# A change to a kernel

A Trainium2 kernel in Tile for eight cores. Each change is traced through the code before it is run; then its result is given, and at the end why.

## The inputs

From the reference program:

~~~python
D_MODEL = 1024
BATCH = 1
SEQ = 1024
DEPTH = 1
MEM_LEN = 256
RMS_EPS = 1e-6
SB_HEADS = 16
SB_HEAD_DIM = 64
SB_WIDTH = SB_HEADS * SB_HEAD_DIM
SB_BLOCK = 128
SSM_EXPAND = 2
SSM_INNER = SSM_EXPAND * D_MODEL
SSM_HEAD_DIM = 64
SSM_HEADS = SSM_INNER // SSM_HEAD_DIM
SSM_GROUPS = 4
SSM_STATE = 128
SSM_CONV = 4
SSM_CHUNK = 128
SSM_CONV_DIM = SSM_INNER + 2 * SSM_GROUPS * SSM_STATE
XA_HEADS = 4
XA_HEAD_DIM = D_MODEL // XA_HEADS
FFN_HIDDEN = ((8 * D_MODEL + 767) // 768) * 256
IN_SIZES = (SB_WIDTH, SB_WIDTH, SB_WIDTH, SSM_INNER, SSM_CONV_DIM, SSM_HEADS, D_MODEL, D_MODEL)
IN_WIDTH = 3 * SB_WIDTH + SSM_INNER + SSM_CONV_DIM + SSM_HEADS + 2 * D_MODEL
kernel_name = "hybrid_stickbreak_ssd_gated_block"
~~~

The reference program's inputs, by name, type and shape, before any split over the cores:

~~~text
x: bfloat16 [1, 1024, 1024]
mem: bfloat16 [1, 256, 1024]
g_pre_mix: bfloat16 [1, 1024]
w_in: bfloat16 [1, 1024, 10272]
conv_w: bfloat16 [1, 4, 3072]
conv_b: bfloat16 [1, 3072]
dt_bias: bfloat16 [1, 32]
a_log: bfloat16 [1, 32]
d_skip: bfloat16 [1, 32]
g_ssm_norm: bfloat16 [1, 2048]
w_br_att: bfloat16 [1, 1024, 1024]
w_br_ssm: bfloat16 [1, 2048, 1024]
w_mix_out: bfloat16 [1, 1024, 1024]
g_post_mix: bfloat16 [1, 1024]
g_pre_xa: bfloat16 [1, 1024]
g_mem: bfloat16 [1, 1024]
w_xq: bfloat16 [1, 1024, 1024]
w_xkv: bfloat16 [1, 1024, 2048]
w_xo: bfloat16 [1, 1024, 1024]
g_post_xa: bfloat16 [1, 1024]
g_pre_ffn: bfloat16 [1, 1024]
w_gu: bfloat16 [1, 1024, 5632]
w_down: bfloat16 [1, 2816, 1024]
g_post_ffn: bfloat16 [1, 1024]
~~~

## The kernel

This version passes the check below. Parts that the changes do not touch are left out, as marked.

~~~python
from concourse import mybir
import concourse.bass as bass
from concourse.libnrt import PhysicalAddress
from concourse.replica_groups import get_dma_mask_from_physical, logical_to_physical_core_id
from contextlib import ExitStack
BF = mybir.dt.bfloat16
HF = mybir.dt.float16
F32 = mybir.dt.float32
AF = mybir.ActivationFunctionType
ALU = mybir.AluOpType
AX = mybir.AxisListType
GROUPS = [list(range(8))]
EPS = 1e-6
def input_shard_spec():
    ax = ("core_a", "core_b", "hbm")
    return {"dt_bias": (None, ax), "a_log": (None, ax), "d_skip": (None, ax)}
def kernel(tc, ins, outs):
    nc = tc.nc
    with ExitStack() as es:
        _body(nc, tc, ins, outs, es)
def _body(nc, tc, ins, outs, es):
    A = lambda k: ins[k]
    x_d, mem_d, w_in = A("x"), A("mem"), A("w_in")
    pid = nc.sync.partition_id()
    act, dve, pool_e, pe = nc.scalar, nc.vector, nc.gpsimd, nc.tensor
    cst = es.enter_context(tc.sbuf_pool(name="cst", bufs=1))
    wp = es.enter_context(tc.sbuf_pool(name="wp", bufs=10))
    ps = es.enter_context(tc.psum_pool(name="ps", bufs=1))
    def big(dt=F32, name="big"):
        return ps.tile([128, 1024], dt, name=name, tag="big", bufs=2)
    def mm(dt=F32, name="mm"):
        return ps.tile([128, 512], dt, name=name, tag="mm", bufs=3)
    def wtile(shape, dt=BF, name="w"):
        return wp.tile(shape, dt, name=name, tag="w")
    def kxn(ap2d):
        return ap2d.rearrange("(k p) c -> p k c", p=128)
    def const(shape, dt, name):
        return cst.tile(shape, dt, name=name)
    def after(inst, prior):
        tc.add_manual_dep(inst.ins, prior.ins.name, mybir.DependencyInfo(mybir.DependencyClass.NoSync, mybir.DependencyReason.DATA), reason="order")
# ... lines 41 to 49 left out
    def row_load(name, src_row, n):
        t = const([128, n], BF, name)
        dma(out=t[:], in_=src_row.to_broadcast([128, n]))
        return t
    def wcols(t, lo, n, off):
        dma(out=t[:, :, lo:lo + n], in_=kxn(w_in[0, :, bass.ds(off, n)]))
    wqk = wtile([128, 8, 256], name="wqk")
# ... lines 57 to 71 left out
    onesf = const([128, 128], F32, "onesf")
    pool_e.memset(onesf[:], 1.0)
    ident = const([128, 128], HF, "ident")
    pool_e.affine_select(out=ident[:], in_=onesf[:], pattern=[[-1, 128]], compare_op=ALU.is_equal, fill=0.0, base=0, channel_multiplier=1)
    identb = const([128, 128], BF, "identb")
    pool_e.affine_select(out=identb[:], in_=onesf[:], pattern=[[-1, 128]], compare_op=ALU.is_equal, fill=0.0, base=0, channel_multiplier=1)
    ones = const([128, 128], HF, "ones")
    dve.memset(ones[:], 1.0)
    def keep_busy(n, lhsT):
        for _ in range(n):
            p = ps.tile([128, 512], F32, name="idle", tag="acc", bufs=1)
            pe.matmul(out=p[:], lhsT=lhsT, rhs=ones[:].unsqueeze(1).to_broadcast([128, 4, 128]), start=True, stop=True)
    keep_busy(9, ones[:])
    mhalf = const([128, 8], F32, "mhalf")
    dve.memset(mhalf[:], -0.5)
    warm = const([128, 8], F32, "warm")
    act.activation(out=warm[:], in_=mhalf[:], func=AF.Square)
    triu = const([128, 128], HF, "triu")
    pool_e.affine_select(out=triu[:], in_=onesf[:], pattern=[[1, 128]], compare_op=ALU.is_ge, fill=0.0, base=0, channel_multiplier=-1)
    nones = const([128, 128], HF, "nones")
    dve.memset(nones[:], -1.0)
    ntril = const([128, 128], HF, "ntril")
    pool_e.affine_select(out=ntril[:], in_=nones[:], pattern=[[-1, 128]], compare_op=ALU.is_ge, fill=0.0, base=0, channel_multiplier=1)
    stril = const([128, 128], HF, "stril")
    pool_e.affine_select(out=stril[:], in_=onesf[:], pattern=[[-1, 128]], compare_op=ALU.is_gt, fill=0.0, base=0, channel_multiplier=1)
    cmean = const([128, 2], BF, "cmean")
    dve.memset(cmean[:], 1.0 / 1024)
    cola = const([128, 8], F32, "cola")
    tp = mm(BF, "tprow")
    pe.transpose(out=tp[:, 0:128], in_=rowa[:], identity=identb[:])
    dve.tensor_copy(out=cola[:], in_=tp[:, 0:8])
    kvall = const([128, 8, 512], HF, "kvall")
    gat = const([128, 8, 2, 128], HF, "gat")
    yrecv = const([128, 8, 256], HF, "yrecv")
    orecv = const([128, 8, 128], HF, "orecv")
    def exchange(out_t, in_t, kind):
        with tc.collective(replica_groups=GROUPS, shared_outs=[out_t], sems=1) as cc:
            (recv,) = cc.sems
            kw = {"repeat": "R p f -> S p R f"} if kind == "ag" else {"rearrange": "R p S f -> S p R f"}
            inc = cc.remote_dma_broadcast_einops(out_t, in_t, remote_sem=recv, **kw)
            cc.wait_inc(recv, 16, acquire=[out_t])
    pows = []
    evacs = []
    def rms_pow(pool, mean, n, name):
        r = pool.tile([128, n], F32, name=name, tag="rp" + str(n), bufs=4)
        evacs.append(dve.tensor_scalar(out=r[:], in0=mean, scalar1=EPS, scalar2=None, op0=ALU.add))
        r2 = pool.tile([128, n], F32, name=name + "p", tag="rq" + str(n), bufs=4)
        pows.append(pool_e.tensor_tensor(out=r2[:], in0=r[:], in1=mhalf[:, 0:n], op=ALU.pow))
        return r2
    mx = ExitStack()
    mp = mx.enter_context(tc.sbuf_pool(name="mix", bufs=1))
    kz = mp.tile([128, 2, 1024], HF, name="kz")
    dve.memset(kz[64:128, 0, :].bitcast(F32), 0.0)
    dve.memset(kz[0:64, 1, :].bitcast(F32), 0.0)
    vz = mp.tile([128, 8, 3, 64], HF, name="vz")
    dve.memset(vz[:, :, 1, :], 0.0)
    xraw = mp.tile([128, 4, 1027], HF, name="xraw", tag="xr")
    dve.memset(xraw[:, :, 0:3], 0.0)
    hT = [wtile([128, 8, 512], HF, name=f"hT{h}") for h in range(2)]
    def stats(src, nm):
        sq = mp.tile([128, 1024], BF, name=f"sq{nm}", tag="wt", bufs=7)
        ss = mp.tile([128, 1], F32, name=f"ss{nm}", tag="ss", bufs=4)
        act.activation(out=sq[:], in_=src, func=AF.Square, scale=1.0 / 32, accum_out=ss[:])
        return rms_pow(mp, ss[:], 1, f"r{nm}")
    def scale_t(src, r2, nm):
        dr = mp.tile([128, 128], HF, name=f"dr{nm}", tag="dr", bufs=2)
        evacs.append(dve.tensor_scalar(out=dr[:], in0=ident[:], scalar1=r2[:, 0:1], scalar2=None, op0=ALU.mult))
        t = big(F32, "tpx")
        for k in range(8):
            pe.matmul(out=t[:, k * 128:(k + 1) * 128], lhsT=src[:, k * 128:(k + 1) * 128], rhs=dr[:], start=True, stop=True)
        return t
    def evac_t(t, dst, gcols):
        g = gcols.unsqueeze(2).to_broadcast([128, 8, 128])
        evacs.append(dve.tensor_tensor(out=dst, in0=t[:].rearrange("p (k t) -> p k t", k=8), in1=g, op=ALU.mult))
    def norm_transpose(src, nm, dst, gcols):
        evac_t(scale_t(src, stats(src, nm), nm), dst, gcols)
    qT = mp.tile([128, 1024], HF, name="qT")
    zsi = mp.tile([128, 8, 256], HF, name="zsi")
    dtr = mp.tile([128, 8, 4], F32, name="dtr")
    def proj_half(w, lo, j, name):
        p = mm(F32, name)
        for k in range(8):
            pe.matmul(out=p[:], lhsT=w[:, k, lo:lo + 128], rhs=hT[j][:, k, :], start=(k == 0), stop=(k == 7))
        return p
    xsrc_ = lambda n: xh[n // 4][:, n % 4, :]
    xdst_ = lambda n: hT[n // 4][:, :, (n % 4) * 128:(n % 4 + 1) * 128]
    def xtile(n):
        norm_transpose(xsrc_(n), f"x{n}", xdst_(n), cola[:])
    def proj_vz(c):
        j, i = c // 4, c % 4
        p = mm(F32, "pvz")
        for k in range(8):
            pe.matmul(out=p[:, 0:388], lhsT=hT[j][:, k, i * 128:(i + 1) * 128], rhs=wvz[:, k, :], start=(k == 0), stop=(k == 7))
        act.activation(out=vz[:, c, 0:3:2, :], in_=p[:, 0:128].rearrange("p (h f) -> p h f", h=2), func=AF.Copy)
        dve.tensor_tensor(out=dtr[:, c, :], in0=p[:, 384:388], in1=dtb[:], op=ALU.add)
        act.activation(out=zsi[:, c, :], in_=p[:, 128:384], func=AF.Copy)
    xr, xt = {}, {}
    for step, n in (("s", 0), ("s", 1), ("t", 0), ("s", 2), ("t", 1), ("e", 0), ("s", 3), ("t", 2), ("e", 1), ("t", 3), ("e", 2), ("e", 3)):
        if step == "s":
            xr[n] = stats(xsrc_(n), f"x{n}")
        elif step == "t":
            xt[n] = scale_t(xsrc_(n), xr[n], f"x{n}")
        else:
            evac_t(xt[n], xdst_(n), cola[:])
    for a, b in zip(evacs[:-1], evacs[1:]):
        after(b, a)
    memt = wtile([128, 2, 1024], name="memt")
# ... lines 179 to 187 left out
    for nm, n in (("g_mem", 8), ("g_pre_xa", 8), ("g_pre_ffn", 8), ("g_ssm_norm", 16), ("g_post_mix", 8), ("g_post_xa", 8)):
# ... lines 189 to 205 left out
    gpf = row_load("gpf", A("g_post_ffn")[0:1, :], 1024)
# ... lines 207 to 229 left out
    na = mp.tile([128, 4], F32, name="na")
    act.activation(out=na[:], in_=alog[:], func=AF.Exp)
    def scores(ch, b, off, out_t, stop):
        for h in range(2):
            pe.matmul(out=out_t[:, h * 512 + off:(h + 1) * 512], lhsT=kz[:, h, b * 128:(b + 1) * 128], rhs=qT[:, ch * 512 + off:(ch + 1) * 512], start=True, stop=stop)
    def view(t, off):
        return t[:].rearrange("p (h t) -> p h t", h=2)[:, :, off:512]
    def diag_mask(ap):
        pool_e.affine_select(out=ap, in_=ap, pattern=[[0, 2], [1, 128]], compare_op=ALU.is_gt, fill=0.0, base=0, channel_multiplier=-1)
    blocks = [(ch, b, max(0, b - 4 * ch) * 128) for ch in range(2) for b in range(4 * ch + 3, -1, -1)]
    gate = mp.tile([128, 8, 2, 128], HF, name="gate")
    bcT = mp.tile([128, 2, 1024], HF, name="bcT")
    xsT = mp.tile([128, 2, 1024], HF, name="xsT")
    L, convd = {}, {}
    def pass1(ch, b, off):
        t = big(F32, "z1")
        scores(ch, b, off, t, True)
        l = mp.tile([128, 2, 512 - off], BF, name=f"L{ch}_{b}")
        act.activation(out=l[:], in_=view(t, off), func=AF.Softplus)
        if b >= 4 * ch:
            diag_mask(l[:, :, 0:128])
        L[ch, b] = l
    def conv_half(s, j):
# ... lines 253 to 257 left out
        for k in range(4):
            tk = mp.tile([128, 1024], HF, name=f"tap{k}", tag="wt", bufs=7)
            dve.tensor_scalar(out=tk[:], in0=xraw[:, s, k:k + 1024], scalar1=cols[:, r_cw + s * 4 + k:r_cw + s * 4 + k + 1], scalar2=None, op0=ALU.mult)
            tap.append(tk)
        pool_e.tensor_tensor(out=tap[0][:], in0=tap[0][:], in1=tap[1][:], op=ALU.add)
        dve.tensor_tensor(out=tap[2][:], in0=tap[2][:], in1=tap[3][:], op=ALU.add)
        cv = mp.tile([128, 1024], HF, name=f"cv{s}", tag="wt", bufs=7)
        dve.tensor_tensor(out=cv[:], in0=tap[0][:], in1=tap[2][:], op=ALU.add)
        convd[s] = cv
    def conv_act(s):
        dst = bcT[:, s - 2, :] if s >= 2 else xsT[:, s, :]
        return act.activation(out=dst, in_=convd[s][:], func=AF.Silu, bias=cols[:, r_cb + s:r_cb + s + 1])
# ... lines 270 to 273 left out
    dt = mp.tile([128, 8, 4], F32, name="dt")
    last_sp = act.activation(out=dt[:], in_=dtr[:], func=AF.Softplus)
    kvm = mp.tile([128, 512], HF, name="kvm")
# ... lines 277 to 309 left out
    btok = mp.tile([128, 8, 128], HF, name="btok")
# ... lines 311 to 316 left out
        after(pool_e.tensor_copy(out=dcol[h * 64:(h + 1) * 64, :], in_=dskip[h * 64:(h + 1) * 64, h:4:2]), pows[-1])
    dgD = mp.tile([128, 2, 128], HF, name="dgD")
    for s in range(2):
        after(dve.tensor_scalar(out=dgD[:, s, :], in0=ident[:], scalar1=dcol[:, s:s + 1], scalar2=None, op0=ALU.mult), evacs[-1])
    xT = const([128, 8, 128], HF, "xT")
# ... lines 322 to 325 left out
    adt = mp.tile([128, 32], HF, name="adt")
# ... lines 327 to 331 left out
    ex = mp.tile([128, 96], F32, name="ex")
# ... lines 333 to 340 left out
    adtm = mp.tile([128, 32, 128], HF, name="adtm")
    for q in range(4):
        dve.tensor_tensor(out=adtm[:, q * 8:(q + 1) * 8, :], in0=stril[:].unsqueeze(1).to_broadcast([128, 8, 128]), in1=adt[:, q * 8:(q + 1) * 8].unsqueeze(2).to_broadcast([128, 8, 128]), op=ALU.mult)
    cbm = mp.tile([128, 8, 128], HF, name="cbm")
# ... lines 345 to 352 left out
    xdw = mp.tile([128, 2, 8, 256], HF, name="xdw", tag="xr")
# ... lines 354 to 362 left out
        pool_e.tensor_tensor(out=v4(xdw[:, 1, c, :]), in0=v4(xdw[:, 0, c, :]), in1=b4(dte[:, c * 4:c * 4 + 4]), op=ALU.mult)
    y = mp.tile([128, 8, 256], HF, name="y")
    prevs = [None]
    def decay(c):
        pd = mm(F32, "pd")
        for h in range(4):
            pe.matmul(out=pd[:, h * 128:(h + 1) * 128], lhsT=adtm[:, c * 4 + h, :], rhs=triu[:], start=True, stop=True)
        dk = mp.tile([128, 4, 128], HF, name="dk", tag="dk", bufs=2)
        act.activation(out=dk[:], in_=pd[:].rearrange("p (h t) -> p h t", h=4), func=AF.Exp)
        M = mp.tile([128, 4, 128], HF, name="M", tag="M", bufs=2)
        dve.tensor_tensor(out=M[:], in0=dk[:], in1=cbm[:, c, :].unsqueeze(1).to_broadcast([128, 4, 128]), op=ALU.mult)
        return M
    def chunk(c, M):
        po = mm(F32, "po")
        for s in range(2):
            pe.matmul(out=po[:, s * 128:(s + 1) * 128], lhsT=xsT[:, s, c * 128:(c + 1) * 128], rhs=dgD[:, s, :], start=True, stop=False)
            for h in (2 * s, 2 * s + 1):
                pe.matmul(out=po[:, h * 64:(h + 1) * 64], lhsT=M[:, h, :], rhs=xdw[:, 0, c, h * 64:(h + 1) * 64], start=False, stop=(h == 2 * s + 1))
        if c > 0:
            pe.matmul(out=po[:, 256:512], lhsT=bcT[:, 1, c * 128:(c + 1) * 128], rhs=prevs[0][:], start=True, stop=True)
            yo = mp.tile([128, 256], F32, name="yo", tag="yo", bufs=2)
            dve.tensor_tensor(out=v4(yo[:]), in0=v4(po[:, 256:512]), in1=b4(eac(c)), op=ALU.mult)
            yt = mp.tile([128, 256], HF, name="yt", tag="yt", bufs=2)
            dve.tensor_tensor(out=yt[:], in0=yo[:], in1=po[:, 0:256], op=ALU.add)
            dve.tensor_tensor(out=y[:, c, :], in0=yt[:], in1=zsi[:, c, :], op=ALU.mult)
        else:
            dve.tensor_tensor(out=y[:, c, :], in0=po[:, 0:256], in1=zsi[:, c, :], op=ALU.mult)
        if c < 7:
            pst = mm(F32, "pst")
            pe.matmul(out=pst[:, 0:256], lhsT=btok[:, c, :], rhs=xdw[:, 1, c, :], start=True, stop=True)
            nprev = mp.tile([128, 256], HF, name="prevh", tag="prevh", bufs=2)
            if c == 0:
                dve.tensor_copy(out=nprev[:], in_=pst[:, 0:256])
            else:
                dp = mp.tile([128, 256], F32, name="dp", tag="dp", bufs=2)
                pool_e.tensor_tensor(out=v4(dp[:]), in0=v4(prevs[0][:]), in1=b4(edc(c)), op=ALU.mult)
                dve.tensor_tensor(out=nprev[:], in0=dp[:], in1=pst[:, 0:256], op=ALU.add)
            prevs[0] = nprev
    oT = mp.tile([128, 8, 128], HF, name="oT")
    st = {}
    def block2(ch, b, off):
        top = 4 * ch + 3
        if b == top:
            st["S"] = mp.tile([128, 2, 512], BF, name="S", tag="S", bufs=1)
            st["acc"] = ps.tile([128, 512], F32, name="oacc", tag="acc", bufs=1)
            st["done"], st["pend"] = 0, []
        S, acc = st["S"], st["acc"]
        soff = off + 128 if b >= 4 * ch else 0
        t = big(F32, "z2")
        l = L[ch, b]
        scores(ch, b, off, t, False)
        for h in range(2):
            lo = h * 512
            last = soff >= 512
            pe.matmul(out=t[:, lo + off:lo + 512], lhsT=ntril[:], rhs=l[:, h, :], start=False, stop=last)
            if not last:
                pe.matmul(out=t[:, lo + soff:lo + 512], lhsT=nones[:], rhs=S[:, h, soff:512], start=False, stop=True)
        w = mp.tile([128, 2, 512], HF, name="w", tag="wt", bufs=7)
        act.activation(out=w[:, :, off:512], in_=view(t, off), func=AF.Exp)
        if b >= 4 * ch:
            diag_mask(w[:, :, off:off + 128])
        if b > 0:
            if b >= 4 * ch:
                dve.tensor_copy(out=S[:, :, off:off + 128], in_=l[:, :, 0:128])
                if off + 128 < 512:
                    dve.tensor_tensor(out=S[:, :, off + 128:512], in0=S[:, :, off + 128:512], in1=l[:, :, 128:], op=ALU.add)
            else:
                dve.tensor_tensor(out=S[:], in0=S[:], in1=l[:], op=ALU.add)
        st["pend"].append((b, off, w))
        if b <= 4 * ch:
            for bb, oo, ww in sorted(st["pend"], key=lambda e: e[1]):
                for h in range(2):
                    st["done"] += 1
                    lv = vz[:, bb].rearrange("p a f -> p (a f)")[:, h * 64:h * 64 + 128]
                    pe.matmul(out=acc[:, oo:512], lhsT=lv, rhs=ww[:, h, oo:512], start=(st["done"] == 1), stop=(st["done"] == 2 * top + 2))
            st["pend"] = []
        if b == 0:
            dve.tensor_copy(out=oT[:, ch * 4:(ch + 1) * 4, :], in_=acc[:].rearrange("p (s t) -> p s t", s=4))
    ynT = wtile([128, 16, 128], HF, name="ynT")
    def group_norm():
        ssg = mp.tile([128, 4], F32, name="ssg")
        jk = mp.tile([128, 512], BF, name="jk", tag="wt", bufs=7)
        yg = yrecv[:].rearrange("p r f -> p (r f)")
        for g in range(4):
            act.activation(out=jk[:], in_=yg[:, g * 512:(g + 1) * 512], func=AF.Square, scale=512 ** -0.5, accum_out=ssg[:, g:g + 1])
        rg = rms_pow(mp, ssg[:], 4, "rg")
        yn = yg
        for g in range(4):
            dve.tensor_scalar(out=yn[:, g * 512:(g + 1) * 512], in0=yg[:, g * 512:(g + 1) * 512], scalar1=rg[:, g:g + 1], scalar2=None, op0=ALU.mult)
            t = mm(HF, "tpy")
            for k in range(4):
                pe.transpose(out=t[:, k * 128:(k + 1) * 128], in_=yn[:, (g * 4 + k) * 128:(g * 4 + k + 1) * 128], identity=ident[:])
            gb = cols[:, w_rows["g_ssm_norm"] + g * 4:w_rows["g_ssm_norm"] + g * 4 + 4].unsqueeze(2).to_broadcast([128, 4, 128])
            dve.tensor_tensor(out=ynT[:, g * 4:(g + 1) * 4, :], in0=t[:].rearrange("p (k t) -> p k t", k=4), in1=gb, op=ALU.mult)
    M = decay(0)
    for i in range(12):
        Mn = decay(i + 1) if i + 1 < 8 else None
        if i < 8:
            chunk(i, M)
            M = Mn
        if i == 7:
            exchange(yrecv[:], y[:], "a2a")
        block2(*blocks[i])
        if i == 8:
            group_norm()
    exchange(orecv[:], oT[:], "a2a")
    mx.close()
    tp_ = es.enter_context(tc.sbuf_pool(name="tok", bufs=1, reuse_waits="tile"))
    wq = es.enter_context(tc.sbuf_pool(name="wq", bufs=4, reuse_waits="tile"))
    def wload(name, src, k0, nk, c0, ncols, second=False):
        t = wq.tile([128, nk, ncols], BF, name=name, tag="wq") if second else wtile([128, nk, ncols], name=name)
        dma(out=t[:], in_=kxn(src[0, k0 * 128:(k0 + nk) * 128, c0:c0 + ncols]))
        return t
    wss = [wload(f"wss{i}", A("w_br_ssm"), i * 4, 4, 0, 1024) for i in range(4)]
    wat = [wload(f"wat{i}", A("w_br_att"), i * 4, 4, 0, 1024) for i in range(2)]
    wmx = [wload(f"wmx{i}", A("w_mix_out"), i * 4, 4, 0, 1024) for i in range(2)]
    wxq = [wload(f"wxq{i}", A("w_xq"), i * 4, 4, 0, 1024) for i in range(2)]
    wxo = [wload(f"wxo{i}", A("w_xo"), i * 4, 4, 0, 1024, True) for i in range(2)]
    pe_last = [None]
    junk = tp_.tile([128, 512], BF, name="junk")
    def mm_cm(out_t, w_of, rhs_of, ks, m0, nm, nk):
        for m in range(nm):
            for k in ks:
                pe_last[0] = pe.matmul(out=out_t[:, m * 128:(m + 1) * 128], lhsT=w_of(k, m0 + m), rhs=rhs_of(k), start=(k == 0), stop=(k == nk - 1))
    def mm_split(w_of, rhs_of, name):
        ts = [mm(F32, name + str(h)) for h in range(2)]
        for k0 in (0, 4):
            for h in range(2):
                for m in range(4):
                    for k in range(k0, k0 + 4):
                        pe.matmul(out=ts[h][:, m * 128:(m + 1) * 128], lhsT=w_of(k, h * 4 + m), rhs=rhs_of(k), start=(k == 0 and m == 0), stop=(k == 7 and m == 3))
        return ts
    wsel = lambda w: (lambda k, m: w[k // 4][:, k % 4, m * 128:(m + 1) * 128])
    gview = lambda g, h: gat[:, h * 4:(h + 1) * 4, g, :]
    v44 = lambda ap: ap.rearrange("p (m t) -> p m t", m=4)
    ms = tp_.tile([128, 8, 128], F32, name="ms")
    mgT = tp_.tile([128, 8, 128], HF, name="mgT")
    for h in range(2):
        t = mm(F32, "pbs")
        mm_cm(t, wsel(wss), lambda k: ynT[:, k, :], range(16), h * 4, 4, 16)
        dve.tensor_tensor(out=ms[:, h * 4:(h + 1) * 4, :], in0=v44(t[:]), in1=gview(1, h), op=ALU.mult)
    for h in range(2):
        t = mm(F32, "pba")
        mm_cm(t, wsel(wat), lambda k: orecv[:, k, :], range(8), h * 4, 4, 8)
        ta = tp_.tile([128, 4, 128], F32, name="ta", tag="ta", bufs=2)
        dve.tensor_tensor(out=ta[:], in0=v44(t[:]), in1=gview(0, h), op=ALU.mult)
        dve.tensor_tensor(out=mgT[:, h * 4:(h + 1) * 4, :], in0=ta[:], in1=ms[:, h * 4:(h + 1) * 4, :], op=ALU.add)
    def token_factor(sq, name):
        p = mm(F32, name)
        for k in range(8):
            pe.matmul(out=p[:, 0:1], lhsT=sq[:, k, :], rhs=cmean[:, 0:1], start=(k == 0), stop=(k == 7))
        return rms_pow(tp_, p[:, 0:1], 1, name)
    def row_of(rr, name):
        d = tp_.tile([128, 128], HF, name=name + "d", tag="dgr", bufs=2)
        dve.tensor_scalar(out=d[:], in0=ident[:], scalar1=rr[:, 0:1], scalar2=None, op0=ALU.mult)
        p = mm(F32, name)
        pe.matmul(out=p[:, 0:128], lhsT=ones[:], rhs=d[:], start=True, stop=True)
        rb = tp_.tile([128, 128], HF, name=name + "b", tag="rb", bufs=2)
        dve.tensor_copy(out=rb[:], in_=p[:, 0:128])
        return rb
    bc4 = lambda ap: ap.unsqueeze(2).to_broadcast([128, 4, 128])
    def post_norm(ts, base, g_post, g_pre, name):
        u = tp_.tile([128, 8, 128], HF, name=name + "u", tag="u", bufs=1)
        sq = tp_.tile([128, 8, 128], BF, name=name + "q", tag="sqc", bufs=2)
        for h in range(2):
            hs = slice(h * 4, h * 4 + 4)
            act.activation(out=sq[:, hs, :], in_=v44(ts[h][:]), func=AF.Square)
            dve.tensor_tensor(out=u[:, hs, :], in0=v44(ts[h][:]), in1=bc4(gcols(g_post)[:, hs]), op=ALU.mult)
        tf = token_factor(sq, name + "f")
        keep_busy(3, sq[:, 7, :])
        rb = row_of(tf, name + "r")
        keep_busy(3, rb[:])
        xn = tp_.tile([128, 8, 128], HF, name=name)
        hx = tp_.tile([128, 8, 128], HF, name=name + "h")
        for h in range(2):
            hs = slice(h * 4, h * 4 + 4)
            dve.tensor_tensor(out=u[:, hs, :], in0=u[:, hs, :], in1=rb[:].unsqueeze(1).to_broadcast([128, 4, 128]), op=ALU.mult)
            dve.tensor_tensor(out=xn[:, hs, :], in0=u[:, hs, :], in1=base[:, hs, :], op=ALU.add)
            for k in range(h * 4, h * 4 + 4):
                dve.tensor_scalar(out=hx[:, k, :], in0=xn[:, k, :], scalar1=gcols(g_pre)[:, k:k + 1], scalar2=None, op0=ALU.mult)
        sq2 = tp_.tile([128, 8, 128], BF, name=name + "q2", tag="sqc", bufs=2)
        act.activation(out=sq2[:], in_=xn[:], func=AF.Square)
        return xn, hx, sq2
    ts = mm_split(wsel(wmx), lambda k: mgT[:, k, :], "pmix")
    x1, h2, sq2 = post_norm(ts, xT, "g_post_mix", "g_pre_xa", "x1")
    ts = mm_split(wsel(wxq), lambda k: h2[:, k, :], "pxq")
    r2 = token_factor(sq2, "f2")
    r2s = tp_.tile([128, 2], F32, name="r2s")
    dve.tensor_scalar(out=r2s[:, 0:1], in0=r2[:, 0:1], scalar1=1.0 / 16, scalar2=None, op0=ALU.mult)
    dve.tensor_scalar(out=r2s[:, 1:2], in0=r2[:, 0:1], scalar1=-1.0 / 16, scalar2=None, op0=ALU.mult)
    xqT = tp_.tile([128, 8, 128], HF, name="xqT")
    act.activation(out=xqT[:, 0:4, :], in_=v44(ts[0][:]), func=AF.Copy)
    dve.tensor_copy(out=xqT[:, 4:8, :], in_=v44(ts[1][:]))
    sc = big(F32, "psc")
    pex = tp_.tile([128, 1024], HF, name="pex")
    sm = tp_.tile([128, 16], F32, name="sm")
    pT = tp_.tile([128, 8, 128], HF, name="pT")
    xoT = tp_.tile([128, 8, 128], HF, name="xoT")
    for h in range(4):
        hs = slice(h * 256, (h + 1) * 256)
        for j in range(2):
            pe.matmul(out=sc[:, hs], lhsT=xqT[:, 2 * h + j, :], rhs=kvall[:, 2 * h + j, 0:256], start=(j == 0), stop=(j == 1))
    for h in range(4):
        hs = slice(h * 256, (h + 1) * 256)
        mxc, nmx, den, rdn = (sm[:, i * 4 + h:i * 4 + h + 1] for i in range(4))
        dve.tensor_reduce(out=mxc, in_=sc[:, hs], axis=AX.X, op=ALU.max)
        dve.tensor_scalar(out=nmx, in0=mxc, scalar1=r2s[:, 1:2], scalar2=None, op0=ALU.mult)
        act.activation(out=pex[:, hs], in_=sc[:, hs], func=AF.Exp, scale=r2s[:, 0:1], bias=nmx, accum_out=den)
        dve.reciprocal(out=rdn, in_=den)
        dve.tensor_scalar(out=pex[:, hs], in0=pex[:, hs], scalar1=rdn, scalar2=None, op0=ALU.mult)
        t = mm(HF, "tpp")
        for j in range(2):
            pe.transpose(out=t[:, j * 128:(j + 1) * 128], in_=pex[:, (2 * h + j) * 128:(2 * h + j + 1) * 128], identity=ident[:])
        act.activation(out=pT[:, 2 * h:2 * h + 2, :], in_=t[:, 0:256].rearrange("p (j t) -> p j t", j=2), func=AF.Copy)
    for hb in range(2):
        t = mm(F32, "pxo")
        for m in range(4):
            R = hb * 4 + m
            for j in range(2):
                pe.matmul(out=t[:, m * 128:(m + 1) * 128], lhsT=kvall[:, R, 256 + j * 128:384 + j * 128], rhs=pT[:, (R // 2) * 2 + j, :], start=(j == 0), stop=(j == 1))
        act.activation(out=xoT[:, hb * 4:(hb + 1) * 4, :], in_=v44(t[:]), func=AF.Copy)
    ts = mm_split(wsel(wxo), lambda k: xoT[:, k, :], "pxo2")
    x2, h3, sq3 = post_norm(ts, x1, "g_post_xa", "g_pre_ffn", "x2")
    actT = tp_.tile([128, 22, 128], HF, name="actT")
    rb3 = None
    for i in range(6):
        nb = 4 if i < 5 else 2
        wgate = wload(f"wgt{i}", A("w_gu"), 0, 8, i * 512, nb * 128, i == 0)
        wup = wload(f"wup{i}", A("w_gu"), 0, 8, 2816 + i * 512, nb * 128, i == 0)
        tg = mm(F32, "pg2")
        mm_cm(tg, lambda k, m: wgate[:, k, m * 128:(m + 1) * 128], lambda k: h3[:, k, :], range(8), 0, nb, 8)
        if rb3 is None:
            rb3 = row_of(token_factor(sq3, "f3"), "r3")
        tu = mm(F32, "pu2")
        mm_cm(tu, lambda k, m: wup[:, k, m * 128:(m + 1) * 128], lambda k: h3[:, k, :], range(8), 0, nb, 8)
        rbb = rb3[:].unsqueeze(1).to_broadcast([128, nb, 128])
        vn = lambda ap: ap.rearrange("p (m t) -> p m t", m=nb)
        gs = tp_.tile([128, nb, 128], F32, name="gs", tag="gs", bufs=2)
        dve.tensor_tensor(out=gs[:], in0=vn(tg[:, 0:nb * 128]), in1=rbb, op=ALU.mult)
        sg = tp_.tile([128, nb, 128], HF, name="sg", tag="sg", bufs=2)
        act.activation(out=sg[:], in_=gs[:], func=AF.Silu)
        us = tp_.tile([128, nb, 128], HF, name="us", tag="us", bufs=2)
        dve.tensor_tensor(out=us[:], in0=vn(tu[:, 0:nb * 128]), in1=rbb, op=ALU.mult)
        dve.tensor_tensor(out=actT[:, i * 4:i * 4 + nb, :], in0=us[:], in1=sg[:], op=ALU.mult)
    last_gu = pe_last[0]
    fin = [wtile([128, 8, 512], name=f"fin{j}") for j in range(2)]
    for f in fin:
        pool_e.memset(f[:], 0.0)
    x2t = tp_.tile([128, 1024], HF, name="x2t")
    t = big(HF, "tx2")
    for k in range(8):
        after(pe.transpose(out=t[:, k * 128:(k + 1) * 128], in_=x2[:, k, :], identity=ident[:]), last_gu)
    act.activation(out=x2t[:], in_=t[:], func=AF.Copy)
    wdn = [wload(f"wdn{i}", A("w_down"), i * 4, 4 if i < 5 else 2, 0, 1024, i < 4) for i in range(6)]
    t = big(F32, "pdn")
    tgd = tp_.tile([128, 1024], F32, name="tgd")
    ssd = tp_.tile([128, 5], F32, name="ssd")
    for j, (a, b) in enumerate(((0, 512), (512, 768), (768, 1024))):
        for k in range(22):
            pe.matmul(out=t[:, a:b], lhsT=actT[:, k, :], rhs=wdn[k // 4][:, k % 4, a:b], start=(k == 0), stop=(k == 21))
        act.activation(out=junk[:, 0:b - a], in_=t[:, a:b], func=AF.Square, scale=1.0 / 32, accum_out=ssd[:, j:j + 1])
        if j == 1:
            dve.tensor_tensor(out=ssd[:, 3:4], in0=ssd[:, 0:1], in1=ssd[:, 1:2], op=ALU.add)
        if j < 2:
            dve.tensor_tensor(out=tgd[:, a:b], in0=t[:, a:b], in1=gpf[:, a:b], op=ALU.mult)
    dve.tensor_tensor(out=ssd[:, 4:5], in0=ssd[:, 2:3], in1=ssd[:, 3:4], op=ALU.add)
    rr = rms_pow(tp_, ssd[:, 4:5], 1, "rfin")
    dve.tensor_tensor(out=tgd[:, 768:1024], in0=t[:, 768:1024], in1=gpf[:, 768:1024], op=ALU.mult)
    o = tp_.tile([128, 1024], BF, name="xout")
    for j in range(2):
        js = slice(j * 512, (j + 1) * 512)
        dve.scalar_tensor_tensor(out=o[:, js], in0=tgd[:, js], scalar=rr[:, 0:1], in1=x2t[:, js], op0=ALU.mult, op1=ALU.add)
    with tc.collective(replica_groups=GROUPS, shared_outs=[f[:] for f in fin], sems=2) as cc:
        for arm in tc.SwitchCoreId([mybir.EngineType.Pool]):
            rank = arm.logical % 8
            phys = lambda r: logical_to_physical_core_id(arm.logical - rank + r, arm.node_id_4) % 128
            mask = lambda a, b: get_dma_mask_from_physical(a, b)
            to = PhysicalAddress.from_phys(phys(0), node_id=arm.node_id_4)
            for j in range(2):
# ... lines 642 to 648 left out
~~~

## The check

Each version is built for the chip and then run in the instruction-level simulator with its race detector on. The run must end, and the outputs must be finite and agree with the reference within bounds. A version can fail by a data race, a semaphore race, a deadlock, NaN or inf, wrong values, a read of memory that it has not written, or a refusal by the build. The simulator fills memory that was never written with NaN and refuses most reads of bytes that still belong to an earlier tile. Tile gives a tile its slot at its first write; tiles of one tag take their slots in the order in which the code first writes them, while other ready work may be reordered; a deadlock over slots is found when the kernel is built.

## Change 1, to the kernel above

~~~diff
--- before.py
+++ after.py
@@ -82,10 +82,8 @@
             p = ps.tile([128, 512], F32, name="idle", tag="acc", bufs=1)
             pe.matmul(out=p[:], lhsT=lhsT, rhs=ones[:].unsqueeze(1).to_broadcast([128, 4, 128]), start=True, stop=True)
     keep_busy(9, ones[:])
-    mhalf = const([128, 8], F32, "mhalf")
-    dve.memset(mhalf[:], -0.5)
     warm = const([128, 8], F32, "warm")
-    act.activation(out=warm[:], in_=mhalf[:], func=AF.Square)
+    act.activation(out=warm[:], in_=onesf[:, 0:8], func=AF.Square)
     triu = const([128, 128], HF, "triu")
     pool_e.affine_select(out=triu[:], in_=onesf[:], pattern=[[1, 128]], compare_op=ALU.is_ge, fill=0.0, base=0, channel_multiplier=-1)
     nones = const([128, 128], HF, "nones")
@@ -114,17 +112,14 @@
     evacs = []
     def rms_pow(pool, mean, n, name):
         r = pool.tile([128, n], F32, name=name, tag="rp" + str(n), bufs=4)
-        evacs.append(dve.tensor_scalar(out=r[:], in0=mean, scalar1=EPS, scalar2=None, op0=ALU.add))
-        r2 = pool.tile([128, n], F32, name=name + "p", tag="rq" + str(n), bufs=4)
-        pows.append(pool_e.tensor_tensor(out=r2[:], in0=r[:], in1=mhalf[:, 0:n], op=ALU.pow))
-        return r2
+        pows.append(pool_e.tensor_scalar(out=r[:], in0=mean, scalar1=EPS, scalar2=-0.5, op0=ALU.add, op1=ALU.pow))
+        return r
     mx = ExitStack()
     mp = mx.enter_context(tc.sbuf_pool(name="mix", bufs=1))
     kz = mp.tile([128, 2, 1024], HF, name="kz")
     dve.memset(kz[64:128, 0, :].bitcast(F32), 0.0)
     dve.memset(kz[0:64, 1, :].bitcast(F32), 0.0)
-    vz = mp.tile([128, 8, 3, 64], HF, name="vz")
-    dve.memset(vz[:, :, 1, :], 0.0)
+    vz = mp.tile([128, 8, 128], HF, name="vz")
     xraw = mp.tile([128, 4, 1027], HF, name="xraw", tag="xr")
     dve.memset(xraw[:, :, 0:3], 0.0)
     hT = [wtile([128, 8, 512], HF, name=f"hT{h}") for h in range(2)]
@@ -162,7 +157,7 @@
         p = mm(F32, "pvz")
         for k in range(8):
             pe.matmul(out=p[:, 0:388], lhsT=hT[j][:, k, i * 128:(i + 1) * 128], rhs=wvz[:, k, :], start=(k == 0), stop=(k == 7))
-        act.activation(out=vz[:, c, 0:3:2, :], in_=p[:, 0:128].rearrange("p (h f) -> p h f", h=2), func=AF.Copy)
+        act.activation(out=vz[:, c, :], in_=p[:, 0:128], func=AF.Copy)
         dve.tensor_tensor(out=dtr[:, c, :], in0=p[:, 384:388], in1=dtb[:], op=ALU.add)
         act.activation(out=zsi[:, c, :], in_=p[:, 128:384], func=AF.Copy)
     xr, xt = {}, {}
@@ -430,21 +425,27 @@
                 dve.tensor_tensor(out=S[:], in0=S[:], in1=l[:], op=ALU.add)
         st["pend"].append((b, off, w))
         if b <= 4 * ch:
-            for bb, oo, ww in sorted(st["pend"], key=lambda e: e[1]):
-                for h in range(2):
-                    st["done"] += 1
-                    lv = vz[:, bb].rearrange("p a f -> p (a f)")[:, h * 64:h * 64 + 128]
-                    pe.matmul(out=acc[:, oo:512], lhsT=lv, rhs=ww[:, h, oo:512], start=(st["done"] == 1), stop=(st["done"] == 2 * top + 2))
+            for bb, oo, ww in st["pend"]:
+                for tb in range(oo // 128, 4):
+                    for h in range(2):
+                        st["done"] += 1
+                        lo = tb * 128 + h * 64
+                        pe.matmul(out=acc[:, lo:lo + 64], lhsT=ww[:, h, tb * 128:(tb + 1) * 128], rhs=vz[:, bb, h * 64:(h + 1) * 64], start=(st["done"] == 1), stop=(st["done"] == 8 * top - 4))
             st["pend"] = []
         if b == 0:
-            dve.tensor_copy(out=oT[:, ch * 4:(ch + 1) * 4, :], in_=acc[:].rearrange("p (s t) -> p s t", s=4))
+            ot = mp.tile([128, 4, 128], HF, name="ot", tag="ot", bufs=1)
+            dve.tensor_copy(out=ot[:], in_=acc[:].rearrange("p (s t) -> p s t", s=4))
+            t = mm(HF, "tpo")
+            for tb in range(4):
+                pe.transpose(out=t[:, tb * 128:(tb + 1) * 128], in_=ot[:, tb, :], identity=ident[:])
+            dve.tensor_copy(out=oT[:, ch * 4:(ch + 1) * 4, :], in_=t[:].rearrange("p (s t) -> p s t", s=4))
     ynT = wtile([128, 16, 128], HF, name="ynT")
     def group_norm():
         ssg = mp.tile([128, 4], F32, name="ssg")
         jk = mp.tile([128, 512], BF, name="jk", tag="wt", bufs=7)
         yg = yrecv[:].rearrange("p r f -> p (r f)")
         for g in range(4):
-            act.activation(out=jk[:], in_=yg[:, g * 512:(g + 1) * 512], func=AF.Square, scale=512 ** -0.5, accum_out=ssg[:, g:g + 1])
+            dve.scalar_tensor_tensor(out=jk[:], in0=yg[:, g * 512:(g + 1) * 512], scalar=1.0 / 512, in1=yg[:, g * 512:(g + 1) * 512], op0=ALU.mult, op1=ALU.mult, accum_out=ssg[:, g:g + 1])
         rg = rms_pow(mp, ssg[:], 4, "rg")
         yn = yg
         for g in range(4):
@@ -454,16 +455,23 @@
                 pe.transpose(out=t[:, k * 128:(k + 1) * 128], in_=yn[:, (g * 4 + k) * 128:(g * 4 + k + 1) * 128], identity=ident[:])
             gb = cols[:, w_rows["g_ssm_norm"] + g * 4:w_rows["g_ssm_norm"] + g * 4 + 4].unsqueeze(2).to_broadcast([128, 4, 128])
             dve.tensor_tensor(out=ynT[:, g * 4:(g + 1) * 4, :], in0=t[:].rearrange("p (k t) -> p k t", k=4), in1=gb, op=ALU.mult)
-    M = decay(0)
-    for i in range(12):
-        Mn = decay(i + 1) if i + 1 < 8 else None
-        if i < 8:
-            chunk(i, M)
-            M = Mn
-        if i == 7:
+    order = [blk for blk in blocks if blk[0] == 1] + [blk for blk in blocks if blk[0] == 0]
+    Ms = {0: decay(0)}
+    nb = 0
+    for step in "BCBCCBCBCBCBCYBBNBBBBB":
+        if step == "B":
+            block2(*order[nb])
+            nb += 1
+        elif step == "C":
+            c = len(Ms) - 1
+            if c < 7:
+                Ms[c + 1] = decay(c + 1)
+            else:
+                Ms[8] = None
+            chunk(c, Ms[c])
+        elif step == "Y":
             exchange(yrecv[:], y[:], "a2a")
-        block2(*blocks[i])
-        if i == 8:
+        else:
             group_norm()
     exchange(orecv[:], oT[:], "a2a")
     mx.close()
@@ -484,8 +492,8 @@
         for m in range(nm):
             for k in ks:
                 pe_last[0] = pe.matmul(out=out_t[:, m * 128:(m + 1) * 128], lhsT=w_of(k, m0 + m), rhs=rhs_of(k), start=(k == 0), stop=(k == nk - 1))
-    def mm_split(w_of, rhs_of, name):
-        ts = [mm(F32, name + str(h)) for h in range(2)]
+    def mm_split(w_of, rhs_of, name, alt=False):
+        ts = [(big if alt else mm)(F32, name + str(h))[:, 0:512] for h in range(2)]
         for k0 in (0, 4):
             for h in range(2):
                 for m in range(4):
@@ -495,22 +503,22 @@
     wsel = lambda w: (lambda k, m: w[k // 4][:, k % 4, m * 128:(m + 1) * 128])
     gview = lambda g, h: gat[:, h * 4:(h + 1) * 4, g, :]
     v44 = lambda ap: ap.rearrange("p (m t) -> p m t", m=4)
-    ms = tp_.tile([128, 8, 128], F32, name="ms")
-    mgT = tp_.tile([128, 8, 128], HF, name="mgT")
+    ms = [tp_.tile([128, 4, 128], F32, name=f"ms{h}") for h in range(2)]
+    mgT = [tp_.tile([128, 4, 128], HF, name=f"mgT{h}") for h in range(2)]
     for h in range(2):
         t = mm(F32, "pbs")
         mm_cm(t, wsel(wss), lambda k: ynT[:, k, :], range(16), h * 4, 4, 16)
-        dve.tensor_tensor(out=ms[:, h * 4:(h + 1) * 4, :], in0=v44(t[:]), in1=gview(1, h), op=ALU.mult)
+        dve.tensor_tensor(out=ms[h][:], in0=v44(t[:]), in1=gview(1, h), op=ALU.mult)
     for h in range(2):
         t = mm(F32, "pba")
         mm_cm(t, wsel(wat), lambda k: orecv[:, k, :], range(8), h * 4, 4, 8)
         ta = tp_.tile([128, 4, 128], F32, name="ta", tag="ta", bufs=2)
         dve.tensor_tensor(out=ta[:], in0=v44(t[:]), in1=gview(0, h), op=ALU.mult)
-        dve.tensor_tensor(out=mgT[:, h * 4:(h + 1) * 4, :], in0=ta[:], in1=ms[:, h * 4:(h + 1) * 4, :], op=ALU.add)
+        dve.tensor_tensor(out=mgT[h][:], in0=ta[:], in1=ms[h][:], op=ALU.add)
     def token_factor(sq, name):
         p = mm(F32, name)
         for k in range(8):
-            pe.matmul(out=p[:, 0:1], lhsT=sq[:, k, :], rhs=cmean[:, 0:1], start=(k == 0), stop=(k == 7))
+            pe.matmul(out=p[:, 0:1], lhsT=sq[k // 4][:, k % 4, :], rhs=cmean[:, 0:1], start=(k == 0), stop=(k == 7))
         return rms_pow(tp_, p[:, 0:1], 1, name)
     def row_of(rr, name):
         d = tp_.tile([128, 128], HF, name=name + "d", tag="dgr", bufs=2)
@@ -522,66 +530,83 @@
         return rb
     bc4 = lambda ap: ap.unsqueeze(2).to_broadcast([128, 4, 128])
     def post_norm(ts, base, g_post, g_pre, name):
-        u = tp_.tile([128, 8, 128], HF, name=name + "u", tag="u", bufs=1)
-        sq = tp_.tile([128, 8, 128], BF, name=name + "q", tag="sqc", bufs=2)
+        halves = lambda dt_, nm: [tp_.tile([128, 4, 128], dt_, name=f"{name}{nm}{h}", tag=f"{nm}{h}", bufs=2) for h in range(2)]
+        u, sq, xn, hx, sq2 = halves(HF, "u"), halves(BF, "q"), halves(HF, "n"), halves(HF, "h"), halves(BF, "p")
+        ops = []
         for h in range(2):
-            hs = slice(h * 4, h * 4 + 4)
-            act.activation(out=sq[:, hs, :], in_=v44(ts[h][:]), func=AF.Square)
-            dve.tensor_tensor(out=u[:, hs, :], in0=v44(ts[h][:]), in1=bc4(gcols(g_post)[:, hs]), op=ALU.mult)
+            act.activation(out=sq[h][:], in_=v44(ts[h]), func=AF.Square)
+            dve.tensor_tensor(out=u[h][:], in0=v44(ts[h]), in1=bc4(gcols(g_post)[:, h * 4:h * 4 + 4]), op=ALU.mult)
         tf = token_factor(sq, name + "f")
-        keep_busy(3, sq[:, 7, :])
+        keep_busy(3, sq[1][:, 3, :])
         rb = row_of(tf, name + "r")
-        keep_busy(3, rb[:])
-        xn = tp_.tile([128, 8, 128], HF, name=name)
-        hx = tp_.tile([128, 8, 128], HF, name=name + "h")
+        keep_busy(2, rb[:])
         for h in range(2):
-            hs = slice(h * 4, h * 4 + 4)
-            dve.tensor_tensor(out=u[:, hs, :], in0=u[:, hs, :], in1=rb[:].unsqueeze(1).to_broadcast([128, 4, 128]), op=ALU.mult)
-            dve.tensor_tensor(out=xn[:, hs, :], in0=u[:, hs, :], in1=base[:, hs, :], op=ALU.add)
-            for k in range(h * 4, h * 4 + 4):
-                dve.tensor_scalar(out=hx[:, k, :], in0=xn[:, k, :], scalar1=gcols(g_pre)[:, k:k + 1], scalar2=None, op0=ALU.mult)
-        sq2 = tp_.tile([128, 8, 128], BF, name=name + "q2", tag="sqc", bufs=2)
-        act.activation(out=sq2[:], in_=xn[:], func=AF.Square)
-        return xn, hx, sq2
-    ts = mm_split(wsel(wmx), lambda k: mgT[:, k, :], "pmix")
-    x1, h2, sq2 = post_norm(ts, xT, "g_post_mix", "g_pre_xa", "x1")
-    ts = mm_split(wsel(wxq), lambda k: h2[:, k, :], "pxq")
+            ops.append(dve.tensor_tensor(out=u[h][:], in0=u[h][:], in1=rb[:].unsqueeze(1).to_broadcast([128, 4, 128]), op=ALU.mult))
+            ops.append(dve.tensor_tensor(out=xn[h][:], in0=u[h][:], in1=base[h], op=ALU.add))
+            for k in range(4):
+                g = gcols(g_pre)[:, h * 4 + k:h * 4 + k + 1]
+                if k == 3:
+                    act.activation(out=hx[h][:, k, :], in_=xn[h][:, k, :], func=AF.Copy, scale=g)
+                else:
+                    ops.append(dve.tensor_scalar(out=hx[h][:, k, :], in0=xn[h][:, k, :], scalar1=g, scalar2=None, op0=ALU.mult))
+        for a, b in zip(ops[:-1], ops[1:]):
+            after(b, a)
+        for h in range(2):
+            act.activation(out=sq2[h][:], in_=xn[h][:], func=AF.Square)
+        return [t_[:] for t_ in xn], hx, sq2
+    ts = mm_split(wsel(wmx), lambda k: mgT[k // 4][:, k % 4, :], "pmix")
+    x1, h2, sq2 = post_norm(ts, [xT[:, 0:4, :], xT[:, 4:8, :]], "g_post_mix", "g_pre_xa", "x1")
+    ts = mm_split(wsel(wxq), lambda k: h2[k // 4][:, k % 4, :], "pxq", True)
     r2 = token_factor(sq2, "f2")
-    r2s = tp_.tile([128, 2], F32, name="r2s")
-    dve.tensor_scalar(out=r2s[:, 0:1], in0=r2[:, 0:1], scalar1=1.0 / 16, scalar2=None, op0=ALU.mult)
-    dve.tensor_scalar(out=r2s[:, 1:2], in0=r2[:, 0:1], scalar1=-1.0 / 16, scalar2=None, op0=ALU.mult)
-    xqT = tp_.tile([128, 8, 128], HF, name="xqT")
-    act.activation(out=xqT[:, 0:4, :], in_=v44(ts[0][:]), func=AF.Copy)
-    dve.tensor_copy(out=xqT[:, 4:8, :], in_=v44(ts[1][:]))
-    sc = big(F32, "psc")
-    pex = tp_.tile([128, 1024], HF, name="pex")
-    sm = tp_.tile([128, 16], F32, name="sm")
-    pT = tp_.tile([128, 8, 128], HF, name="pT")
-    xoT = tp_.tile([128, 8, 128], HF, name="xoT")
+    r2s = tp_.tile([128, 1], F32, name="r2s")
+    r2n = tp_.tile([128, 1], F32, name="r2n")
+    dve.tensor_scalar(out=r2n[:], in0=r2[:, 0:1], scalar1=-1.0 / 16, scalar2=None, op0=ALU.mult)
+    dve.tensor_scalar(out=r2s[:], in0=r2[:, 0:1], scalar1=1.0 / 16, scalar2=None, op0=ALU.mult)
+    xqT = [tp_.tile([128, 4, 128], HF, name=f"xqT{h}") for h in range(2)]
+    act.activation(out=xqT[0][:], in_=v44(ts[0]), func=AF.Copy)
+    dve.tensor_copy(out=xqT[1][:], in_=v44(ts[1]))
+    pT = [tp_.tile([128, 2, 128], HF, name=f"pT{h}") for h in range(4)]
+    xoT = [tp_.tile([128, 4, 128], HF, name=f"xoT{h}") for h in range(2)]
+    scs, pexs, dens = [], [], []
     for h in range(4):
-        hs = slice(h * 256, (h + 1) * 256)
+        if h < 2:
+            sc = big(F32, "psc")
+        else:
+            sc = mm(F32, "psc") if h == 2 else ps.tile([128, 512], F32, name="psc", tag="acc", bufs=1)
         for j in range(2):
-            pe.matmul(out=sc[:, hs], lhsT=xqT[:, 2 * h + j, :], rhs=kvall[:, 2 * h + j, 0:256], start=(j == 0), stop=(j == 1))
-    for h in range(4):
-        hs = slice(h * 256, (h + 1) * 256)
-        mxc, nmx, den, rdn = (sm[:, i * 4 + h:i * 4 + h + 1] for i in range(4))
-        dve.tensor_reduce(out=mxc, in_=sc[:, hs], axis=AX.X, op=ALU.max)
-        dve.tensor_scalar(out=nmx, in0=mxc, scalar1=r2s[:, 1:2], scalar2=None, op0=ALU.mult)
-        act.activation(out=pex[:, hs], in_=sc[:, hs], func=AF.Exp, scale=r2s[:, 0:1], bias=nmx, accum_out=den)
-        dve.reciprocal(out=rdn, in_=den)
-        dve.tensor_scalar(out=pex[:, hs], in0=pex[:, hs], scalar1=rdn, scalar2=None, op0=ALU.mult)
+            pe.matmul(out=sc[:, 0:256], lhsT=xqT[h // 2][:, (2 * h + j) % 4, :], rhs=kvall[:, 2 * h + j, 0:256], start=(j == 0), stop=(j == 1))
+        scs.append(sc)
+    def soft_a(h):
+        mxc = tp_.tile([128, 1], F32, name=f"mxc{h}")
+        nmx = tp_.tile([128, 1], F32, name=f"nmx{h}")
+        den = tp_.tile([128, 1], F32, name=f"den{h}")
+        pex = tp_.tile([128, 256], HF, name=f"pex{h}")
+        dve.tensor_reduce(out=mxc[:], in_=scs[h][:, 0:256], axis=AX.X, op=ALU.max)
+        dve.tensor_scalar(out=nmx[:], in0=mxc[:], scalar1=r2n[:, 0:1], scalar2=None, op0=ALU.mult)
+        act.activation(out=pex[:], in_=scs[h][:, 0:256], func=AF.Exp, scale=r2s[:, 0:1], bias=nmx[:], accum_out=den[:])
+        pexs.append(pex)
+        dens.append(den)
+    def soft_b(h):
+        rdn = tp_.tile([128, 1], F32, name=f"rdn{h}")
+        dve.reciprocal(out=rdn[:], in_=dens[h][:])
+        dve.tensor_scalar(out=pexs[h][:], in0=pexs[h][:], scalar1=rdn[:, 0:1], scalar2=None, op0=ALU.mult)
         t = mm(HF, "tpp")
         for j in range(2):
-            pe.transpose(out=t[:, j * 128:(j + 1) * 128], in_=pex[:, (2 * h + j) * 128:(2 * h + j + 1) * 128], identity=ident[:])
-        act.activation(out=pT[:, 2 * h:2 * h + 2, :], in_=t[:, 0:256].rearrange("p (j t) -> p j t", j=2), func=AF.Copy)
+            pe.transpose(out=t[:, j * 128:(j + 1) * 128], in_=pexs[h][:, j * 128:(j + 1) * 128], identity=ident[:])
+        (dve.tensor_copy if h == 3 else act.copy)(out=pT[h][:], in_=t[:, 0:256].rearrange("p (j t) -> p j t", j=2))
+    for h in range(5):
+        if h < 4:
+            soft_a(h)
+        if h > 0:
+            soft_b(h - 1)
     for hb in range(2):
         t = mm(F32, "pxo")
         for m in range(4):
             R = hb * 4 + m
             for j in range(2):
-                pe.matmul(out=t[:, m * 128:(m + 1) * 128], lhsT=kvall[:, R, 256 + j * 128:384 + j * 128], rhs=pT[:, (R // 2) * 2 + j, :], start=(j == 0), stop=(j == 1))
-        act.activation(out=xoT[:, hb * 4:(hb + 1) * 4, :], in_=v44(t[:]), func=AF.Copy)
-    ts = mm_split(wsel(wxo), lambda k: xoT[:, k, :], "pxo2")
+                pe.matmul(out=t[:, m * 128:(m + 1) * 128], lhsT=kvall[:, R, 256 + j * 128:384 + j * 128], rhs=pT[R // 2][:, j, :], start=(j == 0), stop=(j == 1))
+        act.activation(out=xoT[hb][:], in_=v44(t[:]), func=AF.Copy)
+    ts = mm_split(wsel(wxo), lambda k: xoT[k // 4][:, k % 4, :], "pxo2")
     x2, h3, sq3 = post_norm(ts, x1, "g_post_xa", "g_pre_ffn", "x2")
     actT = tp_.tile([128, 22, 128], HF, name="actT")
     rb3 = None
@@ -590,11 +615,11 @@
         wgate = wload(f"wgt{i}", A("w_gu"), 0, 8, i * 512, nb * 128, i == 0)
         wup = wload(f"wup{i}", A("w_gu"), 0, 8, 2816 + i * 512, nb * 128, i == 0)
         tg = mm(F32, "pg2")
-        mm_cm(tg, lambda k, m: wgate[:, k, m * 128:(m + 1) * 128], lambda k: h3[:, k, :], range(8), 0, nb, 8)
+        mm_cm(tg, lambda k, m: wgate[:, k, m * 128:(m + 1) * 128], lambda k: h3[k // 4][:, k % 4, :], range(8), 0, nb, 8)
         if rb3 is None:
             rb3 = row_of(token_factor(sq3, "f3"), "r3")
         tu = mm(F32, "pu2")
-        mm_cm(tu, lambda k, m: wup[:, k, m * 128:(m + 1) * 128], lambda k: h3[:, k, :], range(8), 0, nb, 8)
+        mm_cm(tu, lambda k, m: wup[:, k, m * 128:(m + 1) * 128], lambda k: h3[k // 4][:, k % 4, :], range(8), 0, nb, 8)
         rbb = rb3[:].unsqueeze(1).to_broadcast([128, nb, 128])
         vn = lambda ap: ap.rearrange("p (m t) -> p m t", m=nb)
         gs = tp_.tile([128, nb, 128], F32, name="gs", tag="gs", bufs=2)
@@ -611,23 +636,24 @@
     x2t = tp_.tile([128, 1024], HF, name="x2t")
     t = big(HF, "tx2")
     for k in range(8):
-        after(pe.transpose(out=t[:, k * 128:(k + 1) * 128], in_=x2[:, k, :], identity=ident[:]), last_gu)
+        after(pe.transpose(out=t[:, k * 128:(k + 1) * 128], in_=x2[k // 4][:, k % 4, :], identity=ident[:]), last_gu)
     act.activation(out=x2t[:], in_=t[:], func=AF.Copy)
     wdn = [wload(f"wdn{i}", A("w_down"), i * 4, 4 if i < 5 else 2, 0, 1024, i < 4) for i in range(6)]
-    t = big(F32, "pdn")
     tgd = tp_.tile([128, 1024], F32, name="tgd")
-    ssd = tp_.tile([128, 5], F32, name="ssd")
+    ssd = [tp_.tile([128, 1], F32, name=f"ssd{i}") for i in range(5)]
     for j, (a, b) in enumerate(((0, 512), (512, 768), (768, 1024))):
+        t = mm(F32, "pdn")[:, 0:b - a]
         for k in range(22):
-            pe.matmul(out=t[:, a:b], lhsT=actT[:, k, :], rhs=wdn[k // 4][:, k % 4, a:b], start=(k == 0), stop=(k == 21))
-        act.activation(out=junk[:, 0:b - a], in_=t[:, a:b], func=AF.Square, scale=1.0 / 32, accum_out=ssd[:, j:j + 1])
+            pe.matmul(out=t, lhsT=actT[:, k, :], rhs=wdn[k // 4][:, k % 4, a:b], start=(k == 0), stop=(k == 21))
+        act.activation(out=junk[:, 0:b - a], in_=t, func=AF.Square, scale=1.0 / 32, accum_out=ssd[j][:])
         if j == 1:
-            dve.tensor_tensor(out=ssd[:, 3:4], in0=ssd[:, 0:1], in1=ssd[:, 1:2], op=ALU.add)
-        if j < 2:
-            dve.tensor_tensor(out=tgd[:, a:b], in0=t[:, a:b], in1=gpf[:, a:b], op=ALU.mult)
-    dve.tensor_tensor(out=ssd[:, 4:5], in0=ssd[:, 2:3], in1=ssd[:, 3:4], op=ALU.add)
-    rr = rms_pow(tp_, ssd[:, 4:5], 1, "rfin")
-    dve.tensor_tensor(out=tgd[:, 768:1024], in0=t[:, 768:1024], in1=gpf[:, 768:1024], op=ALU.mult)
+            dve.tensor_tensor(out=ssd[3][:], in0=ssd[0][:], in1=ssd[1][:], op=ALU.add)
+        if j == 2:
+            tot = dve.tensor_tensor(out=ssd[4][:], in0=ssd[2][:], in1=ssd[3][:], op=ALU.add)
+            rr = rms_pow(tp_, ssd[4][:], 1, "rfin")
+        tg_ = dve.tensor_tensor(out=tgd[:, a:b], in0=t, in1=gpf[:, a:b], op=ALU.mult)
+        if j == 2:
+            after(tg_, tot)
     o = tp_.tile([128, 1024], BF, name="xout")
     for j in range(2):
         js = slice(j * 512, (j + 1) * 512)
~~~

### Trace

1. The hunks in order.
 - `mhalf` and its memset go; `warm` squares `onesf[:, 0:8]`.
 - `rms_pow` becomes one `pool_e.tensor_scalar` with add then pow; tag `rq` goes and `evacs` gets no entry there.
 - `vz` shrinks from [128,8,3,64] to [128,8,128]; its zero memset goes and `proj_vz` writes `vz[:, c, :]`.
 - `block2` forms query-major products of 64 columns in `acc`, stages them in `ot`, transposes into an `mm` tile and copies to `oT`.
 - `group_norm` takes its squares on `dve` with `accum_out`.
 - The main loop is driven by `order`, `Ms` and a string.
 - `mm_split` may use tag `big`; `ms`, `mgT` and the `post_norm` tiles become halves.
 - Cross attention gets per-head tiles, with scores in `big`, `mm` and `acc`.
 - The down projection uses three `mm` tiles and separate `ssd` tiles.

2. `warm`: `onesf` is written by `pool_e.memset(onesf[:], 1.0)` before the read, in F32. This closes. A use of `mhalf` in left-out lines cannot be excluded or assumed.

3. `rms_pow`, by caller.
 - `stats` passes `ss[:]`, a tile of the SBUF pool `mix`.
 - `group_norm` passes `ssg[:]`, also SBUF.
 - The last norm passes `ssd[4][:]`, SBUF.
 - `token_factor` does `p = mm(F32, name)`, eight matmuls into `p[:, 0:1]`, then `return rms_pow(tp_, p[:, 0:1], 1, name)`. `mm` is `ps.tile([128, 512], dt, name=name, tag="mm", bufs=3)` and `ps` is `tc.psum_pool`.
 
 So `mean` is in PSUM for that caller. Which engine reads it? Before the change it was `dve.tensor_scalar(out=r[:], in0=mean, ...)`, and `pool_e` saw only SBUF tiles. Now `pool_e.tensor_scalar(out=r[:], in0=mean, scalar1=EPS, scalar2=-0.5, ...)` reads `mean` itself. `pool_e` is `nc.gpsimd`. The Trainium skill's PSUM page states that GpSimd has no PSUM read or write port and that a GpSimd operation with a PSUM operand fails the back end's verifier. No copy to SBUF stands between `p` and this operand, and the engine is named explicitly, so it is not picked by the scheduler. The refusal is certain for such an instruction, whatever its timing.

4. How often is it met? `post_norm` calls `token_factor(sq, name + "f")` for x1 and x2; `r2 = token_factor(sq2, "f2")` is a third call and `token_factor(sq3, "f3")` a fourth. All four emit the illegal read. The first is `x1f`.

5. Removal of the `evacs` entry: `zip(evacs[:-1], evacs[1:])` still has the `scale_t` and `evac_t` entries, all on `dve`. `after(..., evacs[-1])` finds a non-empty list, and `pows[-1]` is still a pool instruction. The chain follows the code order of the t and e steps, so it has no backward edge among printed lines.

6. `vz` without zeros: the old window of 128 columns used the zero block to place a head. The new `rhs=vz[:, bb, h * 64:(h + 1) * 64]` takes the head alone, and every column of chunk `c` is written by the copy of `p[:, 0:128]`. No unwritten byte is read. With `lhsT=ww[:, h, tb * 128:(tb + 1) * 128]`, K is 128 keys, M is 128 queries and N is 64; the output `acc[:, lo:lo + 64]` fits.

7. Does the stop count match? For ch 0, top is 3; blocks b=3,2,1,0 have off 384,256,128,0, so 1+2+3+4=10 pieces times 2 heads is 20, and 8*3-4=20. For ch 1, b=7..4 give 10 and b=3..0 give 16; 26*2=52, and 8*7-4=52. The start at `done == 1` clears the whole bank's bits over four quadrants; each other 64-column piece overwrites on its first matmul and adds later. The first trip writes columns 384..447, and nothing relies on the removed sort.

8. `ot` is [queries, 4, 128] with head h in columns h*64. Its transposes give [head dim, queries] in HF, matching `ident` and `mm(HF)`, and `oT` has the former layout. `vz` gives up 1024 bytes per partition and `ot` takes 1024, so the pool does not grow here.

9. Driver string. It needs 12 B for `order` (8 + 4) and 8 C for the chunks. Read as BCBCC, BCBCBCBC, Y, BB, N, BBBBB, it gives 2+4+2+5=13 B and 3+4=7 C. If that tally holds, the thirteenth `block2(*order[nb])` indexes past the list while the kernel is being traced, and chunk 7 of `y` is never made before the exchange. That too would stop construction. The verdict does not need this tally, since step 3 stands alone.

10. Reordered blocks: with ch 1 first, `st["S"]` and `st["acc"]` are renewed at b=7 and again at b=3 of ch 0, after the ch 1 copy from `acc`. S columns are first written from the diagonal blocks before they are read: b=7 has `soff` 512 and skips the S matmul, and b=6 reads 384..511, which b=7 wrote. `pend` holds at most four of seven `wt` slots. This closes.

11. `group_norm`: both inputs are the same SBUF view starting in one quadrant, 1/512 replaces the squared scale, and the accumulator is F32. Legal and equal in value.

12. PSUM totals: `big` 2 × 2 banks, `mm` 3, `acc` 1, eight in all. Scores take two `big` tiles after the `pxq` tiles are read out, one `mm` and one `acc`. The third `tpp` may take the `psc` slot of head 2, whose last readers in `soft_a(2)` need only scores and `r2` factors. No cycle.

13. `post_norm` halves: each tag has two slots and two users. `x1` stays live as `base` while x2 takes the other slot. `scale=g` on the ScalarE copy is a per-partition SBUF operand. In the down projection, three `mm` tiles of 512, 256 and 256 columns fit a bank each, and `ssd[0]` to `ssd[2]` are written before their sums.

14. Weighing: the certain fault is the PSUM operand on GpSimd in all four `token_factor` calls, which holds on every schedule. The string tally, if right, stops construction as well. Neither lets the simulator start. The forecast is that the build refuses the kernel, over `in0=mean` on `pool_e` in PSUM.

Verdict before the run: the build refuses it (chance of passing: 3 in 100).

### Result

The version was refused by the build.

~~~text
AssertionError: tensor_scalar on nc.gpsimd: op0=add and op1=pow must each be one of bypass, add, subtract, mult, max, min, is_equal, is_gt, is_ge, is_le, is_lt, the Pool engine's TENSOR_SCALAR op set (neuron-cc: NCC_IXCG966 "Instruction engine check failed (Pool)"; a bit-vector op pair is a Vector-engine-only form there, NCC_IBIR766). not_equal and the bit-vector ops run on nc.vector.tensor_scalar; divide, pow, mod and abs_max on neither engine's tensor_scalar
~~~

## Trying a fix

The message refuses `op1=pow` in a Pool `tensor_scalar`: its set includes add but not pow, and the Vector form has no pow either. The changed `rms_pow` issues exactly that pair, and `stats` meets it first. Step 3 named the same line for another fault, `in0=mean` in PSUM from `token_factor`, which a mere swap of the operation would leave. The repair needs add on `dve` into SBUF, then Pool `tensor_tensor` pow against restored `mhalf`, the form that passed; `warm` keeps `onesf`. Moving pow to `dve.tensor_scalar` would be refused. Step 9's tally also holds: the string reads 13 B and 7 C against 12 blocks and 8 chunks. One C goes before Y and one final B goes.

~~~diff
--- before.py
+++ after.py
@@ -83,4 +83,6 @@
             pe.matmul(out=p[:], lhsT=lhsT, rhs=ones[:].unsqueeze(1).to_broadcast([128, 4, 128]), start=True, stop=True)
     keep_busy(9, ones[:])
+    mhalf = const([128, 8], F32, "mhalf")
+    dve.memset(mhalf[:], -0.5)
     warm = const([128, 8], F32, "warm")
     act.activation(out=warm[:], in_=onesf[:, 0:8], func=AF.Square)
@@ -113,6 +115,8 @@
     def rms_pow(pool, mean, n, name):
         r = pool.tile([128, n], F32, name=name, tag="rp" + str(n), bufs=4)
-        pows.append(pool_e.tensor_scalar(out=r[:], in0=mean, scalar1=EPS, scalar2=-0.5, op0=ALU.add, op1=ALU.pow))
-        return r
+        evacs.append(dve.tensor_scalar(out=r[:], in0=mean, scalar1=EPS, scalar2=None, op0=ALU.add))
+        r2 = pool.tile([128, n], F32, name=name + "p", tag="rq" + str(n), bufs=4)
+        pows.append(pool_e.tensor_tensor(out=r2[:], in0=r[:], in1=mhalf[:, 0:n], op=ALU.pow))
+        return r2
     mx = ExitStack()
     mp = mx.enter_context(tc.sbuf_pool(name="mix", bufs=1))
@@ -459,5 +463,5 @@
     Ms = {0: decay(0)}
     nb = 0
-    for step in "BCBCCBCBCBCBCYBBNBBBBB":
+    for step in "BCBCC" + "BC" * 4 + "CYBBN" + "B" * 4:
         if step == "B":
             block2(*order[nb])
~~~

The Vector add reads SBUF or PSUM, and Pool then reads SBUF alone, through the instruction that the passing kernel used. The new string gives 2+4+2+4=12 B and 3+4+1=8 C, with Y after the eighth chunk and N after the eight ch 1 blocks. The restored small tiles take little space. The risk lies in what the early refusal hid: `accum_out` in `scalar_tensor_tensor`, SBUF totals after the mix pool closes, or slot order. The patch probably passes. Chance of passing: 80 in 100.

The patched version passed the check.

The pass confirms that the build accepts add on `dve` and `pow` in Pool's `tensor_tensor`, and that the rest of the change holds with the new string; it was not run on a chip. No run tested the string or the PSUM read alone. The patch cures the fault. It gives up the fused instruction, as the message requires. It also puts the adds back into the `evacs` order, which no fault required.

## Why change 1 failed

The deciding rule comes from the message: an instruction form has its own set of operations per engine, and for Pool's `tensor_scalar` the builder asserts it when the instruction is made. Before the change, Pool's `tensor_scalar` was not used in `rms_pow`: the add stood on `dve` and the power in Pool's `tensor_tensor`, which takes it.

The first printed call comes from the entry `("s", 0)`, where `mean` is `ss[:]`, an SBUF tile, so the operand's memory plays no part. Construction stops there, before `group_norm`, the driver string and every `token_factor`.

No run showed a second fault, but the code holds two more. The Trainium skill's PSUM page bars the Pool engine from PSUM, and `dve` as reader protected `token_factor`. The driver string must hold as many `B` and `C` steps as there are blocks and chunks; the old loop took both from its index.

On a chip. The build refuses this version, so no program exists and nothing reaches a chip.

The trace in hindsight. The forecast was right, but by a wrong cause: step 3 blamed the PSUM operand, while the message names `pow`. Step 1 notes the instruction "with add then pow" and step 3 quotes it with its operations cut off; neither asks whether `op1=ALU.pow` is legal there.

Step 14 is false in "over `in0=mean` on `pool_e` in PSUM": the assertion is on the operation pair, met first with the SBUF tile `ss`.

The PSUM read is a further fault by the skill's PSUM page, but its refusal was not run. The patched version lacks it, as the add is on `dve` for every caller.

Step 9's tally holds; the stop it foresees was not run. Steps 2 and 5 leave hidden lines open; the pass of the patched version, which restores `mhalf` and the `evacs` entry, settles neither.

To carry over. When two elementwise instructions are fused into one Pool `tensor_scalar`, check each of `op0` and `op1` against that instruction's own operation set, since `pow` is accepted in Pool's `tensor_tensor` but refused there. Check each caller's operand memory as well, because Pool cannot read PSUM.
